# A change to a kernel

A Trainium2 kernel in raw Bass. Each change is traced through the code before it is run; then its result is given, and at the end why.

## The inputs

From the reference program:

~~~python
D_MODEL = 1024
BATCH = 1
SEQ = 256
DEPTH = 2
GRID_W = 64
CTX_LEN = 256
N_MIXERS = 4
HEAD_DIM = 64
ATTN_SCALE = HEAD_DIM ** -0.5
ROPE_THETA = 10000.0
NORM_EPS = 1e-6
Q_BLOCK = 128
N_MOD = 6
DA_HEADS = D_MODEL // (2 * HEAD_DIM)
NA_HEADS = D_MODEL // HEAD_DIM
NA_ROWS_MAX = 8
NA_COLS = 16
LRU_WIDTH = D_MODEL
LRU_BLOCK = 256
LRU_BLOCKS = LRU_WIDTH // LRU_BLOCK
LRU_CONV = 4
LRU_C = 8.0
GQA_Q_HEADS = D_MODEL // HEAD_DIM
GQA_KV_HEADS = GQA_Q_HEADS // 4
D_FF = 4 * D_MODEL
N_FOX = 6
N_DSA = 5
N_SB = 5
N_IDX_HEADS = 8
IDX_DIM = 64
TOPK_MAX = 256
N_MEM = 256
N_CA_HEADS = 4
CA_HEAD_DIM = 128
D_FF_2 = 2816
N_BRANCH = 3
HALF_STEP = 0.5
FGATE_BIAS_OFFSET = 3.0
FOX_W = N_FOX * HEAD_DIM
DSA_W = N_DSA * HEAD_DIM
SB_W = N_SB * HEAD_DIM
CA_W = N_CA_HEADS * CA_HEAD_DIM
IN_SPLITS = (3 * FOX_W, N_FOX, 3 * DSA_W, N_IDX_HEADS * IDX_DIM, IDX_DIM, N_IDX_HEADS, 3 * SB_W, N_BRANCH * D_MODEL)
_drawn_inputs = setup_inputs
def setup_inputs(seed=0):
    out = dict(first_inputs(seed))
    for name, value in second_inputs(seed + 1).items():
        if name != "x":
            out[name + "_2"] = value
    return out
def setup_inputs(seed=0):
    import zlib
    import numpy as np
    out = dict(_drawn_inputs(seed))
    spreads = {}
    factors = {'norm1_g': 6.374,
     'norm2_g': 3.005,
     'a_q_norm_g': 8.0,
     'a_k_norm_g': 8.0,
     'a_lambda_q1': 4.54,
     'a_lambda_k1': 5.833,
     'a_lambda_q2': 4.504,
     'a_lambda_k2': 5.464,
     'a_subln_g': 5.749,
     'b_q_norm_g': 8.0,
     'b_k_norm_g': 8.0,
     'b_rpb': 8.0,
     'ffn1_norm_2': 4.157,
     'mix_norm_2': 2.883,
     'b_fgate_2': 49.704,
     'ca_norm_2': 8.0,
     'mem_norm_2': 8.0,
     'ffn2_norm_2': 5.457,
     'final_norm_2': 7.895}
    for name, (base, spread) in spreads.items():
        noise = np.random.default_rng([zlib.crc32(name.encode()), seed]).standard_normal(out[name].shape)
        drawn = base * np.exp(spread * noise) if base else spread * noise
        out[name] = jnp.asarray(drawn.astype(out[name].dtype))
    for name, factor in factors.items():
        out[name] = (out[name] * factor).astype(out[name].dtype)
    return out
~~~

## The kernel

This version passes the check below. Parts that the changes do not touch are left out, as marked.

~~~python
import math
from contextlib import ExitStack
import numpy as np
import concourse.bass as bass
from concourse import mybir
F32 = mybir.dt.float32
F32R = mybir.dt.float32r
I32 = mybir.dt.int32
ALU = mybir.AluOpType
ACT = mybir.ActivationFunctionType
P = 128
D = 1024
KT = D // P
S = 256
CTX = slice(0, S)
LAT = slice(S, 2 * S)
ALL = slice(0, 2 * S)
DEPTH = 2
HEAD = 64
GRID_W = 64
FF1 = 4 * D
FF2 = 2816
N_MOD = 6
# ... lines 24 to 32 left out
RPB_R, RPB_C = 2 * NA_ROWS_MAX - 1, 2 * NA_COLS - 1
N_FOX, N_DSA, N_SB, N_IDX = 6, 5, 5, 8
# ... lines 35 to 50 left out
RING = 3
SPLIT = 2
# ... lines 53 to 68 left out
def constant_pack():
# ... lines 70 to 111 left out
    half = HEAD // 2
# ... lines 113 to 121 left out
        assert key not in self.where, key
# ... lines 123 to 127 left out
    def nth(self, key):
        return self.where[key] + 1
# ... lines 130 to 137 left out
    def more(self, sem, n=1):
        self.count[sem.name] = self.count.get(sem.name, 0) + n
        return self.count[sem.name]
# ... lines 141 to 147 left out
def head_norm(i, lag):
    h, rest = divmod(i - lag, 4)
    return h if rest == 0 and 0 <= h < DA_HEADS else None
def stick_step(i, lag):
    h, rest = divmod(i - lag, 2)
# ... lines 153 to 172 left out
def program(nc, I, out):
    ctx = ExitStack()
    with ctx:
        start = (nc.sbuf_base + 31) // 32 * 32
        here, where = [start], {}
        ctx.enter_context(nc.sbuf_tensor("arena", [P, ARENA // 4], F32))
# ... lines 179 to 187 left out
        def sem(name):
            sems[name] = ctx.enter_context(nc.semaphore(name))
            return sems[name]
        XT = place("XT", [P, KT, 2 * S])
        HTh = place("HTh", [P, KT, 2 * S], F32R)
        HTl = place("HTl", [P, KT, 2 * S], F32R)
# ... lines 194 to 205 left out
        MOD = place("MOD", [P, DEPTH, N_MOD * KT, 2])
        AM = place("AM", [P, 2, KT, 2])
        gq = place("gq", [P, 6])
        lamt = place("lamt", [P, 8])
        bfg = place("bfg", [P, DEPTH, N_FOX])
        RS = place("RS", [P, 2 * S])
        RM = place("RM", [P, S])
        XQ = place("XQ", [P, 2, 2 * S])
        T12 = place("T12", [P, 2, S])
        T1, T2 = T12[:, 0, :], T12[:, 1, :]
        NT = T12[:, :, :].rearrange("p a b -> p (a b)")
        Lb = place("Lb", [P, 4, 512])
        Pb = place("Pb", [P, 6, 512])
        PT = place("PT", [P, 2, 512])
        TMP = place("TMP", [P, 2, 512])
# ... lines 221 to 224 left out
        rs = place("rs", [P, 3, 2])
        rr = place("rr", [P, 3, 2])
# ... lines 227 to 261 left out
        M = G[:, 0:KT, :]
# ... lines 263 to 269 left out
        def bias_rows(c):
            out = []
            for t in range(2):
                for r in range(2):
                    at = 4 * c * RPB_R * RPB_C + (NA_ROWS_MAX - 1 - 2 * t - r) * RPB_C + NA_COLS - 1
                    for h in range(4):
                        src = bass.AP(tensor=I["b_rpb"].tensor, offset=at + h * RPB_R * RPB_C - (GRID_W - 1),
                                      ap=[[1, GRID_W], [RPB_C, S // GRID_W], [1, GRID_W]])
                        dst = bias[c][(1 - r) * GRID_W:(2 - r) * GRID_W, t, h, :].rearrange("p (a b) -> p a b", b=GRID_W)
                        out.append((dst, src))
            return out
# ... lines 281 to 283 left out
        O_AT = {"fox": 0, "dsa": 3, "sb": 6, "near": 0, "mem": 0}
# ... lines 285 to 287 left out
        a_full, a_free = sem("a_full"), sem("a_free")
        v_full, v_free = sem("v_full"), sem("v_free")
        A, V = Pool(pa, a_full, a_free), Pool(pv, v_full, v_free)
# ... lines 291 to 296 left out
        lo_ready = sem("lo_ready")
# ... lines 298 to 305 left out
        bias_late = [sem(f"bias_late{i}") for i in range(2)]
        bias_ok = sem("bias_ok")
        c_zero = sem("c_zero")
        c_ready = sem("c_ready")
        sq_ready = sem("sq_ready")
        h_ready = sem("h_ready")
# ... lines 312 to 317 stand in the diff
        lam_p = sem("lam_p")
        lam_e = sem("lam_e")
        pos_in = sem("pos_in")
        fb_ready = sem("fb_ready")
        ang_ok = sem("ang_ok")
# ... lines 323 to 328 stand in the diff
        z_dif = sem("z_dif")
        silu_ready = sem("silu_ready")
        log_ready = sem("log_ready")
# ... lines 332 to 340 left out
        blocks = []
# ... lines 342 to 350 left out
        def columns_of_modulation(m):
            layer, n = later_modulation(m)
            return I["w_mod"][layer], n * 256
        def first_weights(i):
            w = I["a_w_qkv" if i == 0 else "b_w_qkv"][0]
            if i == 0:
# ... lines 357 to 359 left out
                for n in range(12):
                    if n < 11:
                        columns(w, (n + 1) * 256, 256)
                    for src, c in later[2 * n:2 * n + 2] if n < 8 else later[8 + n:9 + n]:
                        columns(src, c, 256, False)
                for src, c in later[QK_MOD:]:
                    columns(src, c, 256, False)
# ... lines 367 to 372 stand in the diff
                    by_columns(I["w_mlp1"][i], c * n, (c + 1) * n)
                if c:
                    by_columns(I["w_mlp2"][i][(c - 1) * n:c * n], 0, D, SLOT // CHUNK)
        def ffn_weights(gu, down):
# ... lines 377 to 379 left out
            half = FF2 // 2
            for n in range(KT):
                for r in range(2):
                    columns(down[r * half:(r + 1) * half], n * P, P)
# ... lines 384 to 390 left out
        def second_weights(l):
# ... lines 392 to 409 left out
            head_out(I["w_sb_out_2"][l], N_SB, slice(HEAD, P))
            by_columns(I["w_out_2"][l], 0, D)
            by_columns(I["ca_w_kv_2"][l], 0, 2 * CA_W)
# ... lines 413 to 418 stand in the diff
            second_weights(l)
        splits = [i for i, b in enumerate(blocks) if b[0]]
        raws = [i for i, b in enumerate(blocks) if not b[0]]
        def loaded(i):
            return 16 * sum(len(blocks[j][3]) for j in range(i % RING, i + 1, RING))
        def halves_of(i):
            _, tiles, width, parts = blocks[i]
# ... lines 426 to 464 left out
        for name, key in (("norm1", "norm1_g"), ("norm2", "norm2_g"), ("bmod", "b_mod"), ("ffn1", "ffn1_norm_2"),
                          ("mix", "mix_norm_2"), ("ca", "ca_norm_2"), ("mem", "mem_norm_2"), ("ffn2", "ffn2_norm_2"),
                          ("subln", "a_subln_g")):
            put_rows(name, I[key].rearrange("l (k p) -> (l k) p", p=P))
        put_rows("final", I["final_norm_2"].rearrange("(k p) -> k p", p=P))
        for name, key in (("aq", "a_q_norm_g"), ("ak", "a_k_norm_g"), ("bq", "b_q_norm_g"), ("bk", "b_k_norm_g")):
# ... lines 471 to 479 left out
        def _(pe):
# ... lines 481 to 528 left out
            def ht(cols_):
                return lambda k: (HTh[:, k, cols_], HTl[:, k, cols_])
# ... lines 531 to 534 left out
            def linear(pool, key, n0, offsets, x, N, ready=False, rows=lambda k: slice(0, P), tile_ready=lo_ready):
                wh, wl = split_slot()
                tiles = wh.shape[1]
                def weight(k, c):
                    return wh[rows(k), k, c:c + P], wl[rows(k), k, c:c + P]
# ... lines 540 to 546 left out
            def side_by_side(keys, N, tiles, weight, x, tile_ready=lo_ready):
                banks = []
                for pool, key in keys:
                    if pool.taken():
                        pe.wait_ge(pool.free, pool.taken())
                    banks.append(pool.take(key))
                for k in range(tiles):
                    pe.wait_ge(tile_ready, seen.more(tile_ready))
                    for j, (pool, key) in enumerate(keys):
                        m = passes(banks[j][:, 0:N], weight(k, j), x(k), k == 0, k == tiles - 1)
                        if k == tiles - 1:
                            m.then_inc(pool.full, 1)
# ... lines 559 to 570 left out
            def norm(key, tcols):
                N = tcols.stop - tcols.start
                group(A, key, lambda b: b[:, 0:N],
                      [(C("ones")[:, 0:P], squares(k)[:, 0:N], lambda: pe.wait_ge(sq_ready, seen.more(sq_ready)))
                       for k in range(KT)])
# ... lines 576 to 619 left out
            def next_modulation(n):
                if n < LATER_MOD:
                    condition_rows(A, ("modr", n))
                if n:
                    pe.wait_ge(a_free, A.nth(("modr", n - 1)))
                    if A.taken():
                        pe.wait_ge(a_free, A.taken())
# ... lines 627 to 630 left out
            def attention(tag, kind, todo, scores, values, dv, o_rows, also=lambda i: None):
                for i in range(len(todo) + 3):
# ... lines 633 to 642 left out
                    if 0 <= i - 2 < len(todo):
                        u = i - 2
                        n = todo[u][2] // P
                        pe.wait_ge(pn_ready, seen.more(pn_ready))
                        if A.taken():
                            pe.wait_ge(a_free, A.taken())
                        b = A.take((tag, "T", u))
                        src = Pb[:, u % 3 * 2, :]
                        for t in range(n):
                            turn(b[:, t * P:(t + 1) * P], src[:, t * P:(t + 1) * P], a_full if t == n - 1 else None)
                    if i >= 3:
                        u = i - 3
                        h, qt, nk = todo[u]
                        pe.wait_ge(a_free, A.nth((tag, "T", u)))
# ... lines 657 to 664 left out
            def near_attention(tag):
                for s in range(len(NEAR_STEPS) + 3):
                    if s < len(NEAR_STEPS):
                        pair, t = NEAR_STEPS[s]
                        for m in range(2):
                            if V.taken():
                                pe.wait_ge(v_free, V.taken())
                            mm(V.take((tag, "S", s, m))[:, 0:512], Qn[sub(m), pair, t * P:(t + 1) * P],
# ... lines 673 to 679 stand in the diff
                            for k in range(4):
                                turn(b[:, k * P:(k + 1) * P], Pb[:, (s - 2) % 3 * 2 + m, k * P:(k + 1) * P],
                                     a_full if k == 3 else None)
                    if s >= 3:
                        pair, t = NEAR_STEPS[s - 3]
                        pe.wait_ge(a_free, A.nth((tag, "T", s - 3, 1)))
# ... lines 686 to 694 left out
            def first_layer(i):
                if i == 0:
                    modulation(0)
                else:
                    norm(("n1", i), ALL)
                tiles = qk_tiles(i)
                order = len(tiles)
                for j in range(order + 2):
                    if j < order:
                        if j % 2 == 0:
                            wh, wl = split_slot()
                            at = state["block"]
                        c = tiles[j][1]
# ... lines 708 to 717 stand in the diff
                            used(A, ("qk", i, j), at)
                    if 0 <= j - 1 < order:
                        c = tiles[j - 1][1]
                        n = c.stop - c.start
                        pe.wait_ge(a_free, A.nth(("qk", i, j - 1)))
# ... lines 723 to 725 left out
                    if j >= 2 and i == 0:
                        pe.wait_ge(qn_ready, seen.more(qn_ready))
                        group(V, ("qr", i, j - 2), lambda b: b[:, 0:S], [(C("pairs"), tiles[j - 2][0][:, LAT], None)])
# ... lines 729 to 734 left out
                if i == 0:
                    pe.wait_ge(q_ready, seen.more(q_ready, order))
                    todo = units("diff")
                    pe.wait_ge(a_free, A.nth((("v", i, 3), 3)))
# ... lines 739 to 753 left out
                    src = ht(ALL)
                else:
                    pe.wait_ge(qn_ready, seen.more(qn_ready, order))
                    pe.wait_ge(a_free, A.nth((("v", i, 3), 3)))
# ... lines 758 to 760 left out
                    src = quarters(lambda k: O_AT["near"] + k)
# ... lines 762 to 764 left out
                for c in range(FF1 // P // CHUNK + 1):
# ... lines 766 to 773 left out
                    if c:
                        pe.wait_ge(lo_ready, seen.more(lo_ready, CHUNK))
# ... lines 776 to 779 left out
            def ffn(l, which):
                tag = ("f", l, which)
                for j in range(FF2 // P):
                    wh, wl = split_slot()
                    keys = [(V, (tag, "g", j)), (V, (tag, "u", j))]
                    def weight(k, s):
                        return wh[:, k, s * P:(s + 1) * P], wl[:, k, s * P:(s + 1) * P]
# ... lines 787 to 794 left out
                half = FF2 // P // 2
# ... lines 796 to 964 left out
            for t in range(2):
                for half in range(2):
                    if A.taken():
                        pe.wait_ge(a_free, A.taken())
# ... lines 969 to 973 left out
        def _(act):
            seen = Seen()
            steps = [0]
            def step(ins):
                steps[0] += 1
                ins.then_inc(act_step, 1)
                act.wait_ge(act_step, steps[0])
            qn_base = [0]
            prepared = [0]
            def prepare(parts=(0, 1)):
                p = prepared[0]
                if p == len(splits):
                    return
                prepared[0] += parts[-1]
                i = splits[p]
                if parts[0] == 0:
                    act.wait_ge(w_ready[i % RING], loaded(i))
                    if p >= SPLIT:
                        full, value = done[splits[p - SPLIT]]
                        act.wait_ge(full, value)
                for half in parts:
                    for rows, a, b in halves_of(i)[half]:
                        ins = nc.scalar.activation(Wh[rows, p % SPLIT, a:b], ring[rows, i % RING, a:b], ACT.Copy)
                    ins.then_inc(w_hi, 1)
            def rounded(hi, t):
                act.wait_ge(t_ready, seen.more(t_ready))
                nc.scalar.activation(hi, t, ACT.Copy).then_inc(hi_ready, 1)
            def square(k, tcols, source):
                act.wait_ge(v_free, V.nth(source))
                nc.scalar.activation(squares(k)[:, 0:tcols.stop - tcols.start], XT[:, k, tcols], ACT.Square).then_inc(sq_ready, 1)
# ... lines 1004 to 1017 left out
            def inverse_root(root, mean, sums, count):
# ... lines 1019 to 1021 left out
                nc.scalar.activation(root, root, ACT.Exp, scale=-0.5).then_inc(a_free, 1)
            def shifted(shift, tcols, layer):
                for k in range(KT):
                    act.wait_ge(t_ready, seen.more(t_ready))
                    for half, w in halves(tcols):
                        ins = nc.scalar.activation(HTh[:, k, half], TMP[:, k % 2, half], ACT.Identity,
                                                   bias=MOD[:, layer, shift * KT + k, w:w + 1])
                    ins.then_inc(hi_ready, 1)
            def norm(key, tcols, root, shift=None, mean=XQ[:, 0, :], split=False, layer=0, rest=False):
                N = tcols.stop - tcols.start
                act.wait_ge(a_full, A.nth(key))
                b = A.bank(key)
                inverse_root(root[:, 0:N], mean[:, 0:N], b[:, 0:N], D)
# ... lines 1035 to 1042 stand in the diff
            def halves(tcols):
                return [x for x in ((CTX, 1), (LAT, 0)) if tcols in (x[0], ALL)]
            def copy(key, dst, src, scale=1.0, func=ACT.Copy):
                act.wait_ge(a_full, A.nth(key))
                b = A.bank(key)
                nc.scalar.activation(dst, src(b), func, scale=scale).then_inc(a_free, 1)
            def next_modulation(n):
                if n < LATER_MOD:
                    copy(("modr", n), modtwo[:, n % 2, :], lambda b: b[:, 0:256])
                if n:
                    act.wait_ge(a_full, A.nth(("modt", n - 1)))
                    b = A.bank(("modt", n - 1))
                    layer, block = later_modulation(n - 1)
                    for j in range(2):
                        t = 2 * block + j
                        ins = nc.scalar.activation(MOD[:, layer, t, :], b[:, 2 * j:2 * j + 2], ACT.Identity,
                                                   bias=col("bmod", layer * N_MOD * KT + t))
                    ins.then_inc(a_free, 1)
            def attention(tag, kind, todo, also=lambda i: None, after=lambda i: None):
                maps = 2 if kind == "diff" else 1
                for i in range(len(todo) + 2):
                    if i < len(todo):
                        n = todo[i][2]
                        for m in range(maps):
                            act.wait_ge(v_free, V.nth((tag, "S", i, m)))
                            nc.scalar.activation(Pb[:, i % 3 * 2 + m, 0:n], Lb[:, i % 2 * 2 + m, 0:n], ACT.Exp,
                                                 bias=nm[:, i % 2, m:m + 1], scale=-1.0,
                                                 accum_out=rs[:, i % 3, m:m + 1]).then_inc(p_ready, 1)
# ... lines 1071 to 1076 left out
            def near_attention(tag):
                for s in range(len(NEAR_STEPS) + 2):
                    if s < len(NEAR_STEPS):
                        for m in range(2):
                            act.wait_ge(v_free, V.nth((tag, "S", s, m)))
                            nc.scalar.activation(Pb[:, s % 3 * 2 + m, :], Lb[:, s % 2 * 2 + m, :], ACT.Exp,
                                                 bias=nm[:, s % 2, m:m + 1], scale=-1.0,
                                                 accum_out=rs[:, s % 3, m:m + 1]).then_inc(p_ready, 1)
# ... lines 1085 to 1087 left out
            def first_layer(i):
                if i == 0:
                    log_exp_table()
                    for k in range(KT):
                        square(k, ALL, ("x", k))
                    norm(("n1", i), ALL, RS)
                    for _ in range(SPLIT):
# ... lines 1095 to 1103 stand in the diff
                        act.wait_ge(a_full, A.nth(("qk", i, t)))
                        b = A.bank(("qk", i, t))
                        made = backward(b[:, 0:n]) if i and t < KT else b[:, 0:n]
                        nc.scalar.activation(dst[:, 0:n], made, ACT.Copy)
                        nc.scalar.activation(SQ[:, t % 2, 0:n], made, ACT.Square).then_inc(a_free, 1)
                        if t % 2:
                            prepare()
                    if j >= 1:
                        c = tiles[j - 1][1]
                        n = c.stop - c.start
                        act.wait_ge(a_full, A.nth(("qs", i, j - 1)))
                        b = A.bank(("qs", i, j - 1))
                        if j >= 3:
                            act.wait_ge(qn_ready, qn_base[0] + j - 2)
                        inverse_root(RQ[:, (j - 1) % 2, 0:n], XQ[:, (j - 1) % 2, 0:n], b[:, 0:n], HEAD)
                    if i == 0 and j < len(tiles):
                        next_modulation(j)
                qn_base[0] += len(tiles)
                for n in range(4):
                    for t in range(4):
                        copy((("v", i, n), t), Va[:, t, n * 256:(n + 1) * 256], lambda b: b[:, 0:256])
# ... lines 1125 to 1128 left out
                if i == 0:
                    todo = units("diff")
                    def head_norms(step_):
# ... lines 1132 to 1136 left out
                        if h is not None:
                            act.wait_ge(a_full, A.nth(("os", i, h)))
                            b = A.bank(("os", i, h))
                            inverse_root(RQ[:, h % 2, :], XQ[:, h % 2, :], b[:, 0:512], P)
# ... lines 1141 to 1147 left out
                        if h is not None:
                            rounded(HTh[:, h, :], TMP[:, h % 2, :])
                    attention(("att", i), "diff", todo, head_norms)
                    for step_ in range(len(todo) + 2, HEAD_NORM_STEPS):
# ... lines 1152 to 1160 stand in the diff
                    square_block(("o", i), n, 2, tc)
                norm(("n2", i), tc, RS, 3, layer=i, rest=True)
                for c in range(FF1 // P // CHUNK + 1):
                    if i == DEPTH - 1 and c == MEMORY_CHUNK + 1:
                        for k in range(KT):
                            square(k, CTX, ("m", k))
                        norm(("nm",), CTX, RM, None, SQ[:, 0, :])
                    if c < FF1 // P // CHUNK:
                        if c >= 2:
                            act.wait_ge(v_full, V.nth((("dn", i, c - 2), KT - 1)))
                        for j in range(CHUNK):
                            copy((("up", i), c * CHUNK + j), XQ[:, j % 2, 0:N], lambda b: b[:, 0:N], 1.0, ACT.Relu)
# ... lines 1173 to 1253 left out
                pairs_of((tag, "qk"), [x[:, t, :] for x, t in pair_tiles(q, k)], lambda j: SCALE if j < 3 else 1.0)
# ... lines 1255 to 1334 left out
            src = [I[x][0].rearrange("(t p) d -> p t d", p=P) for x in ("ctx", "x")]
# ... lines 1336 to 1359 left out
        def _(dve):
            seen = Seen()
            steps = [0]
            v = nc.vector
            def step(ins):
                steps[0] += 1
                ins.then_inc(dve_step, 1)
                dve.wait_ge(dve_step, steps[0])
            def halves(tcols):
                return [x for x in ((CTX, 1), (LAT, 0)) if tcols in (x[0], ALL)]
            def copy_in(key, dst, src, lo=None):
                dve.wait_ge(v_full, V.nth(key))
                b = V.bank(key)
                ins = v.tensor_copy(dst, src(b))
                if lo is not None:
                    step(ins)
                    ins = v.tensor_tensor(lo, src(b), dst.bitcast(F32), ALU.subtract)
                ins.then_inc(v_free, 1)
            prepared = [0]
            def prepare(parts=(0, 1)):
                p = prepared[0]
                if p == len(splits):
                    return
                prepared[0] += parts[-1]
                i = splits[p]
                for half in parts:
                    dve.wait_ge(w_hi, 2 * p + half + 1)
                    for rows, a, b in halves_of(i)[half]:
                        ins = v.tensor_tensor(Wl[rows, p % SPLIT, a:b], ring[rows, i % RING, a:b],
                                              Wh[rows, p % SPLIT, a:b].bitcast(F32), ALU.subtract)
                    ins.then_inc(w_split, 1)
            def rest(hi, lo, t):
# ... lines 1392 to 1434 left out
            def newton(r, x, t):
                step(v.scalar_tensor_tensor(t, r, -0.5, r, ALU.mult, ALU.mult))
                step(v.tensor_tensor(t, t, x, ALU.mult))
                step(v.scalar_tensor_tensor(r, t, 1.5, r, ALU.add, ALU.mult))
# ... lines 1439 to 1441 left out
            def normed(terms, shift):
                for k in range(KT + 1):
                    if k < KT:
                        for half, gain, r in terms:
                            ins = v.scalar_tensor_tensor(TMP[:, k % 2, half], XT[:, k, half], gain(k), r, ALU.mult, ALU.mult)
                        ins.then_inc(t_ready, 1)
                    if k:
                        j = k - 1
                        dve.wait_ge(hi_ready, seen.more(hi_ready))
                        for half, _, _ in terms:
                            t, hi = TMP[:, j % 2, half], HTh[:, j, half].bitcast(F32)
                            ins = v.scalar_tensor_tensor(HTl[:, j, half], t, shift(j, half), hi, ALU.add, ALU.subtract)
                        ins.then_inc(lo_ready, 1)
                        dve.wait_ge(lo_ready, seen.more(lo_ready))
# ... lines 1456 to 1467 left out
            def norm(key, name, k0):
                root(key, RS, S)
                normed_quarters(LAT, lambda k: col(name, k0 + k), RS[:, 0:S], X_AT)
# ... lines 1471 to 1481 left out
            def residual(keys, factor, tiles=range(KT), per_block=0):
                for k in tiles:
                    dve.wait_ge(v_full, V.nth(keys(k)))
                    b = V.bank(keys(k))
                    v.scalar_tensor_tensor(XT[:, k, LAT], b[:, 0:S], factor, XT[:, k, LAT],
                                           ALU.mult, ALU.add).then_inc(v_free, 1)
# ... lines 1488 to 1492 left out
            def attention(tag, kind, todo, mask, scale, o_dst, also=lambda i: None):
                maps = 2 if kind == "diff" else 1
                for i in range(len(todo) + 3):
                    if i < len(todo):
                        n = todo[i][2]
                        for m in range(maps):
# ... lines 1499 to 1501 left out
                            v.tensor_tensor_reduce(Lb[:, i % 2 * 2 + m, 0:n], b[:, 0:n], mask(*todo[i]), -scale, -NEG,
                                                   ALU.add, ALU.min, nm[:, i % 2, m:m + 1]).then_inc(v_free, 1)
                    if 0 <= i - 1 < len(todo):
# ... lines 1505 to 1509 left out
                        if maps == 1:
                            v.tensor_scalar(p0, p0, rr[:, u % 3, 0:1], None, ALU.mult).then_inc(pn_ready, 1)
                        else:
                            step(v.tensor_tensor(rr[:, u % 3, 1:2], rr[:, u % 3, 1:2], lamt[:, 5:6], ALU.mult))
                            step(v.tensor_scalar(p0, p0, rr[:, u % 3, 0:1], None, ALU.mult))
                            v.scalar_tensor_tensor(p0, Pb[:, u % 3 * 2 + 1, 0:n], rr[:, u % 3, 1:2], p0,
                                                   ALU.mult, ALU.add).then_inc(pn_ready, 1)
# ... lines 1517 to 1523 left out
            def near_attention(tag):
                for s in range(len(NEAR_STEPS) + 3):
                    if s < len(NEAR_STEPS):
# ... lines 1527 to 1529 left out
                        for m in range(2):
# ... lines 1531 to 1535 left out
                            step(v.tensor_tensor_reduce(Lb[:, at, CTX], b[:, CTX], zeros(S), -1.0, -NEG,
                                                        ALU.add, ALU.min, first))
                            v.tensor_tensor_reduce(Lb[:, at, LAT], b[:, LAT], bias[h // 4][:, t, h % 4, :], -1.0, first,
# ... lines 1539 to 1545 stand in the diff
                        copy_in((tag, "O", s - 3), quarter(HTh, j)[:, t * P:(t + 1) * P],
                                lambda b: backward(b[:, 0:P]), quarter(HTl, j)[:, t * P:(t + 1) * P])
            def two_heads(at):
                def place_of(h, t):
                    r, q = sub(h), slice(t * P, (t + 1) * P)
                    return r, quarter(HTh, at + h // 2)[r, q], quarter(HTl, at + h // 2)[r, q]
                return place_of
            def rotated(x, m, key, cos, sin):
                step(v.tensor_tensor(T1[0:m, :], x, cos[0:m, :], ALU.mult))
                dve.wait_ge(v_full, V.nth(key))
                b = V.bank(key)
                v.tensor_tensor(T2[0:m, :], b[0:m, 0:S], sin[0:m, :], ALU.mult).then_inc(v_free, 1)
                dve.wait_ge(v_free, V.nth(key))
                v.tensor_tensor(x, T1[0:m, :], T2[0:m, :], ALU.add).then_inc(q_ready, 1)
                dve.wait_ge(q_ready, seen.more(q_ready))
            def first_layer(i):
                if i == 0:
                    modulation()
# ... lines 1564 to 1579 stand in the diff
                        x, c, which = tiles[j]
                        n = c.stop - c.start
                        if j % 2:
                            prepare()
                        r = RQ[:, j % 2, 0:n]
                        dve.wait_ge(a_free, A.nth(("qs", i, j)))
                        newton(r, XQ[:, j % 2, 0:n], NT[:, 0:n])
                        g = gq[:, 2 * i + (which == "k"):2 * i + (which == "k") + 1]
                        v.scalar_tensor_tensor(x[:, 0:n], x[:, 0:n], g, r, ALU.mult, ALU.mult).then_inc(qn_ready, 1)
                        dve.wait_ge(qn_ready, seen.more(qn_ready))
                    if i == 0 and j >= 1:
                        rotated(tiles[j - 1][0][:, LAT], P, ("qr", i, j - 1), C("cos"), C("sin"))
                for _ in range(4 if i else 2):
                    prepare()
                if i == 0:
                    todo = units("diff")
                    def head_norms(step_):
                        h = head_norm(step_, 10)
                        if h is not None:
                            r = RQ[:, h % 2, :]
                            dve.wait_ge(a_free, A.nth(("os", i, h)))
# ... lines 1601 to 1613 left out
                    dve.wait_ge(a_free, A.nth(("modt", LATER_MOD - 1)))
# ... lines 1615 to 1622 left out
                for c in range(FF1 // P // CHUNK + 1):
# ... lines 1624 to 1627 left out
                    if c < FF1 // P // CHUNK:
                        for j in range(CHUNK):
                            key = (("up", i), c * CHUNK + j)
                            t = TMP[:, j % 2, 0:N]
                            dve.wait_ge(a_free, A.nth(key))
                            v.tensor_tensor(t, XQ[:, j % 2, 0:N], XQ[:, j % 2, 0:N], ALU.mult).then_inc(t_ready, 1)
# ... lines 1634 to 1643 left out
            def scaled(name, l, k):
                v.tensor_scalar(TMP[:, k % 2, 0:S], XT[:, k, LAT], col(name, l * KT + k), None, ALU.mult).then_inc(t_ready, 1)
# ... lines 1646 to 1701 left out
            def merge(l, br, blocks_=range(2)):
                dve.wait_ge(g_ready, 3 * l + br + 1)
                for n in [4 * c + j for c in blocks_ for j in range(4)]:
# ... lines 1705 to 1707 left out
                    dst = M[:, n, :] if br == 0 else T12[:, n % 2, :]
# ... lines 1709 to 1719 left out
            def mixer(l):
# ... lines 1721 to 1725 left out
                for t in range(2):
                    dve.wait_ge(a_free, A.nth((("fv", l, 1), t)))
                    ins = v.tensor_tensor(fga[:, t, :], fga[:, t, :], bfg[:, l, :], ALU.add)
# ... lines 1729 to 1742 left out
                def index(n):
                    for t, h in index_steps(n):
# ... lines 1745 to 1748 left out
                        if h == 0:
                            ins = v.tensor_scalar(s, x, wix[:, t, h:h + 1], None, ALU.mult)
                        else:
                            ins = v.scalar_tensor_tensor(s, x, wix[:, t, h:h + 1], s, ALU.mult, ALU.add)
# ... lines 1753 to 1757 left out
                for j in range(3):
                    prepare()
                    if j == 0:
                        copy_in(("cum", l), cum, lambda b: b[0:N_FOX, 0:S])
                        dve.wait_ge(v_free, V.nth(("cum", l)))
                        for h in range(N_FOX):
                            ins = v.tensor_scalar(cumh[:, h, :], cum, C("ident")[0:N_FOX, h:h + 1], None, ALU.mult)
# ... lines 1765 to 1811 left out
                dve.wait_ge(a_free, A.nth((("g", l), GATE_TILES - 1)))
# ... lines 1813 to 1859 left out
            root(("fin",), RS, S)
            for k in range(KT):
                v.scalar_tensor_tensor(HTf[:, k, LAT], XT[:, k, LAT], col("final", k), RS[:, 0:S],
                                       ALU.mult, ALU.mult).then_inc(h_ready, 1)
        @block.gpsimd
        def _(pool):
# ... lines 1866 to 1871 stand in the diff
            for j, name in enumerate(("a_lambda_q1", "a_lambda_k1", "a_lambda_q2", "a_lambda_k2")):
                pool.dma_start(lamv[:, j, :], spread(I[name], [[1, HEAD]])).then_inc(small_in, 16)
# ... lines 1874 to 1879 stand in the diff
                pool.wait_ge(bias_in, (c + 1) * 16 * 16)
                for n in range(8):
# ... lines 1882 to 1890 stand in the diff
                    for n in range(s % 4 * 2, s % 4 * 2 + 2):
                        mask_columns(2 + s // 4, n)
            pool.wait_ge(v_free, V.nth((("att", 1), "O", len(NEAR_STEPS) - 1)))
            pool.dma_start(posi[:, :], spread(I["positions_2"], [[1, S]])).then_inc(pos_in, 16)
            pool.dma_start(memtok[:, :, :], I["mem_2"][0].rearrange("(t p) d -> p t d", p=P)).then_inc(mem_in, 16)
            for l in range(DEPTH):
                for step_ in range(STICK_STEPS):
                    h = stick_step(step_, 3)
                    if h is not None:
                        z = Z[:, h % 3, :]
                        pool.wait_ge(z_dif, l * N_SB + h + 1)
                        nc.gpsimd.tensor_tensor(z, z, C("before"), ALU.mult).then_inc(z_one, 1)
                    h = stick_step(step_, 6)
                    if h is not None:
                        w = TMP[:, h % 2, :]
                        pool.wait_ge(z_exp, l * N_SB + h + 1)
                        nc.gpsimd.tensor_tensor(w, w, C("before"), ALU.mult).then_inc(z_att, 1)
                for n in range(KT):
                    pool.wait_ge(m_hi, l * KT + n + 1)
                    nc.gpsimd.tensor_tensor(quarter(HTl, M_AT[n]), TMP[:, n % 2, 0:S],
                                            quarter(HTh, M_AT[n]).bitcast(F32), ALU.subtract).then_inc(m_ready, 1)
        @block.sync
        def _(sp):
            sp.dma_start(con[:, 0:P], I["pack"][:, 0:P]).then_inc(ident_in, 16)
            sp.dma_start(rowc[0:KT, 0, :], I["c"].rearrange("l (k p) -> (l k) p", p=P)).then_inc(cond_in, 16)
            sp.dma_start(rowc[KT:2 * KT, 0, :], I["c_ctx"].rearrange("(k p) -> k p", p=P)).then_inc(cond_in, 16)
            for i, (_, tiles, width, parts) in enumerate(blocks):
                if i >= RING:
                    if blocks[i - RING][0]:
                        sp.wait_ge(w_split, 2 * (splits.index(i - RING) + 1))
                    else:
                        full, value = done[i - RING]
                        sp.wait_ge(full, value)
# ... lines 1924 to 1929 stand in the diff
_INS = ["x", "c", "ctx", "c_ctx", "norm1_g", "norm2_g", "w_mod", "b_mod", "w_mlp1", "w_mlp2", "a_w_qkv", "a_q_norm_g",
        "a_k_norm_g", "a_lambda_q1", "a_lambda_k1", "a_lambda_q2", "a_lambda_k2", "a_subln_g", "a_w_o", "b_w_qkv",
        "b_q_norm_g", "b_k_norm_g", "b_rpb", "b_w_o", "mem_2", "positions_2", "ffn1_norm_2", "ffn1_w_gu_2",
# ... lines 1933 to 1950 left out
~~~

## The check

Each version is built for the chip and then run in the instruction-level simulator with its race detector on. The run must end, and the outputs must be finite and agree with the reference within bounds. A version can fail by a data race, a semaphore race, a deadlock, NaN or inf, wrong values, a read of memory that it has not written, or a refusal by the build. The simulator fills memory that was never written with NaN and refuses most reads of bytes that still belong to an earlier tile. The race detector takes semaphore waits and drains, with what follows from them, as order. Queue order serves between TensorE's matmuls and transposes, except in the row-tile case below; on another engine it does not order a compute instruction's write after an earlier compute instruction's read, whatever the distance. It also counts as data races, when nothing orders them, two engines on one PSUM bank and 32-partition quadrant, reads included; two matmuls from different row tiles of one tiling mode into one bank and quadrant; and two Pool instructions in which different Q7 cores both read or both write the same 16 partitions, the cores being counted from each operand's start partition. A wait on an engine's compute instruction covers its earlier compute instructions. Most reads of SBUF or PSUM bytes last written under another tensor's name are refused, padding included.

## Change 1, to the kernel above

~~~diff
--- before.py
+++ after.py
@@ -312,6 +312,7 @@
         qn_ready = sem("qn_ready")
         q_ready = sem("q_ready")
         rr_ready = sem("rr_ready")
+        dv_ready = sem("dv_ready")
         p_ready = sem("p_ready")
         pn_ready = sem("pn_ready")
         o_sq = sem("o_sq")
@@ -323,6 +324,11 @@
         rope_ok = sem("rope_ok")
         fe_ready = sem("fe_ready")
         f_ready = sem("f_ready")
+        am_ready = sem("am_ready")
+        pool_step = sem("pool_step")
+        ct_ready = sem("ct_ready")
+        ch_rounded = sem("ch_rounded")
+        cl_ready = sem("cl_ready")
         ix_used = sem("ix_used")
         ch_ready = sem("ch_ready")
         g_ready = sem("g_ready")
@@ -367,6 +373,8 @@
             else:
                 by_columns(w, 0, 3 * D)
             by_columns(I["a_w_o" if i == 0 else "b_w_o"][0], 0, D)
+            if i == 1:
+                late_bias.append(len(blocks))
             n = CHUNK * P
             for c in range(FF1 // n + 1):
                 if c < FF1 // n:
@@ -413,6 +421,7 @@
             by_columns(I["ca_w_q_2"][l], 0, CA_W)
             by_columns(I["ca_w_o_2"][l], 0, D, 512)
             ffn_weights(I["ffn2_w_gu_2"][l], I["ffn2_w_down_2"][l])
+        late_bias = []
         for i in range(DEPTH):
             first_weights(i)
         for l in range(DEPTH):
@@ -673,7 +682,8 @@
                                Ka[sub(m), pair, 0:512], True, True, v_full)
                     if 0 <= s - 2 < len(NEAR_STEPS):
                         for m in range(2):
-                            pe.wait_ge(pn_ready, seen.more(pn_ready))
+                            ready = pn_ready if m else dv_ready
+                            pe.wait_ge(ready, seen.more(ready))
                             if A.taken():
                                 pe.wait_ge(a_free, A.taken())
                             b = A.take((tag, "T", s - 2, m))
@@ -708,10 +718,10 @@
                         n = c.stop - c.start
                         def weight(k, f):
                             return wh[:, k, f * P:(f + 1) * P], wl[:, k, f * P:(f + 1) * P]
-                        if i and j == KT:
-                            pe.wait_ge(lo_ready, seen.more(lo_ready, KT))
                         if j == 0:
                             side_by_side([(A, ("qk", i, 0)), (A, ("qk", i, 1))], n, KT, weight, ht(c))
+                        elif i and j == KT:
+                            side_by_side([(A, ("qk", i, j))], n, KT, lambda k, f: weight(k, j % 2), ht(c), cl_ready)
                         elif j > 1:
                             group3(A, ("qk", i, j), lambda b: b[:, 0:n], [(weight(k, j % 2), ht(c)(k)) for k in range(KT)])
                         if j % 2:
@@ -1035,8 +1045,7 @@
                 if rest:
                     prepare((1,))
                 if shift is not None:
-                    for part in (LAT, CTX) if key == ("n1", 1) else (tcols,):
-                        shifted(shift, part, layer)
+                    shifted(shift, LAT if key == ("n1", 1) else tcols, layer)
                 elif split:
                     for k in range(KT):
                         rounded(quarter(HTh, X_AT + k), TMP[:, k % 2, 0:S])
@@ -1095,9 +1104,12 @@
                         prepare()
                     shifted(0, ALL, i)
                 else:
-                    norm(("n1", i), ALL, RS, 0, layer=i, rest=True)
+                    norm(("n1", i), ALL, RS, 0, mean=PT[:, 1, :], layer=i, rest=True)
                 tiles = qk_tiles(i)
                 for j in range(len(tiles) + 1):
+                    if i and 1 <= j <= KT:
+                        act.wait_ge(ct_ready, j)
+                        nc.scalar.activation(HTh[:, j - 1, CTX], TMP[:, (j - 1) % 2, CTX], ACT.Copy).then_inc(ch_rounded, 1)
                     for t in ((0, 1) if j == 0 else (j,) if 1 < j < len(tiles) else ()):
                         dst, c, _ = tiles[t]
                         n = c.stop - c.start
@@ -1152,9 +1164,6 @@
                         head_norms(step_)
                     N, tc = 512, ALL
                 else:
-                    for c in (2, 3):
-                        for dst, src in bias_rows(c):
-                            nc.scalar.dma_start(dst, src).then_inc(bias_late[c - 2], 16)
                     near_attention(("att", i))
                     N, tc = S, LAT
                 for n in range(4):
@@ -1539,7 +1548,10 @@
                                                    ALU.add, ALU.min, nm[:, s % 2, m:m + 1]).then_inc(v_free, 1)
                     if 0 <= s - 1 < len(NEAR_STEPS):
                         dve.wait_ge(p_ready, seen.more(p_ready, 2))
-                        v.reciprocal(rr[:, (s - 1) % 3, :], rs[:, (s - 1) % 3, :]).then_inc(rr_ready, 1)
+                        u = (s - 1) % 3
+                        v.reciprocal(rr[:, u, :], rs[:, u, :]).then_inc(rr_ready, 1)
+                        dve.wait_ge(rr_ready, seen.more(rr_ready))
+                        v.tensor_scalar(Pb[:, 2 * u, :], Pb[:, 2 * u, :], rr[:, u, 0:1], None, ALU.mult).then_inc(dv_ready, 1)
                     if s >= 3:
                         pair, t = NEAR_STEPS[s - 3]
                         j = O_AT["near"] + pair
@@ -1564,16 +1576,14 @@
                     gains(0, 0)
                 else:
                     gains(1, 0, 1)
+                    v.tensor_copy(gq[:, 5:6], gq[:, 4:5]).then_inc(am_ready, 1)
                 if i == 0:
                     norm_mod(("n1", i), ALL, 0, i)
                 else:
                     dve.wait_ge(a_free, A.nth(("n1", i)))
-                    for part in (LAT, CTX):
-                        newton(RS[:, part], XQ[:, 0, part], NT[:, part])
-                        normed([(part, lambda k: AM[:, 0, k, int(part == CTX):int(part == CTX) + 1], RS[:, part])],
-                               lambda k, half: MOD[:, i, k, int(half == CTX):int(half == CTX) + 1])
-                        if part == LAT:
-                            prepare((1,))
+                    newton(RS[:, LAT], PT[:, 1, LAT], NT[:, LAT])
+                    normed([(LAT, lambda k: AM[:, 0, k, 0:1], RS[:, LAT])], lambda k, half: MOD[:, i, k, 0:1])
+                    prepare((1,))
                 tiles = qk_tiles(i)
                 for j in range(len(tiles) + 1):
                     if j < len(tiles):
@@ -1866,6 +1876,32 @@
             def mask_columns(c, n):
                 x = bias[c][:, n // 4, n % 4, :]
                 nc.gpsimd.tensor_tensor(x, x, C("ncol"), ALU.add).then_inc(bias_ok, 1)
+            steps = [0]
+            def step(ins):
+                steps[0] += 1
+                ins.then_inc(pool_step, 1)
+                pool.wait_ge(pool_step, steps[0])
+            def context_norm():
+                r, x, t = RS[:, CTX], PT[:, 1, CTX], PT[:, 0, CTX]
+                g = nc.gpsimd
+                pool.wait_ge(am_ready, 1)
+                pool.wait_ge(a_free, A.nth(("n1", 1)))
+                step(g.tensor_tensor(t, r, r, ALU.mult))
+                step(g.tensor_tensor(t, t, x, ALU.mult))
+                step(g.tensor_scalar(t, t, -0.5, 1.5, ALU.mult, ALU.add))
+                step(g.tensor_tensor(r, r, t, ALU.mult))
+                for k in range(KT + 1):
+                    if k < KT:
+                        u = TMP[:, k % 2, CTX]
+                        if k >= 2:
+                            pool.wait_ge(cl_ready, k - 1)
+                        step(g.tensor_tensor(u, XT[:, k, CTX], r, ALU.mult))
+                        g.tensor_scalar(u, u, AM[:, 0, k, 1:2], MOD[:, 1, k, 1:2], ALU.mult, ALU.add).then_inc(ct_ready, 1)
+                    if k:
+                        j = k - 1
+                        pool.wait_ge(ch_rounded, k)
+                        g.tensor_tensor(HTl[:, j, CTX], TMP[:, j % 2, CTX], HTh[:, j, CTX].bitcast(F32),
+                                        ALU.subtract).then_inc(cl_ready, 1)
             nc.gpsimd.memset(cT, 0.0).then_inc(c_zero, 1)
             for tile, p0, n, lo, hi, src in row_loads:
                 pool.dma_start(rowt[p0:p0 + n, tile, lo:hi], src).then_inc(rows_in, 16)
@@ -1874,6 +1910,7 @@
             pool.dma_start(bfg[:, :, :], spread(I["b_fgate_2"], [[N_FOX, DEPTH], [1, N_FOX]])).then_inc(small_in, 16)
             pool.wait_ge(const_in, 16)
             pool.wait_ge(v_free, V.nth((("dn", 0, FF1 // P // CHUNK - 1), KT - 1)))
+            context_norm()
             for c in range(2):
                 for dst, src in bias_rows(c):
                     pool.dma_start(dst, src).then_inc(bias_in, 16)
@@ -1882,9 +1919,8 @@
                     mask_columns(c, n)
             for s in range(len(NEAR_STEPS)):
                 pool.wait_ge(rr_ready, s + 1)
-                for m in range(2):
-                    p = Pb[:, s % 3 * 2 + m, :]
-                    nc.gpsimd.tensor_scalar(p, p, rr[:, s % 3, m:m + 1], None, ALU.mult).then_inc(pn_ready, 1)
+                p = Pb[:, s % 3 * 2 + 1, :]
+                nc.gpsimd.tensor_scalar(p, p, rr[:, s % 3, 1:2], None, ALU.mult).then_inc(pn_ready, 1)
                 if s in (0, 4):
                     pool.wait_ge(bias_late[s // 4], 16 * 16)
                 if s < 8:
@@ -1924,6 +1960,11 @@
                 slot = ring[:, i % RING, 0:tiles * width].rearrange("p (t n) -> p t n", n=width)
                 for t0, m, c0, n, rows, src in parts:
                     sp.dma_start(slot[rows, t0:t0 + m, c0:c0 + n], src).then_inc(w_ready[i % RING], 16)
+                if i in late_bias:
+                    sp.wait_ge(a_full, A.nth((("v", 1, 3), 3)))
+                    for c in (2, 3):
+                        for dst, src in bias_rows(c):
+                            sp.dma_start(dst, src).then_inc(bias_late[c - 2], 16)
             sp.wait_ge(a_free, A.nth(("out", 1, 1)))
             sp.dma_start(out[0].rearrange("(t p) d -> p t d", p=P), otok[:, :, :]).then_inc(out_done, 16)
             sp.wait_ge(out_done, 16)
~~~

### Trace

1. Hunks in order.
- Semaphores `dv_ready`, `am_ready`, `pool_step`, `ct_ready`, `ch_rounded`, `cl_ready` are added.
- `late_bias` records the index of the first MLP block of layer 1.
- PE near attention: map 0 waits `dv_ready`, map 1 waits `pn_ready`.
- PE `first_layer`: the `lo_ready` wait for 8 at `j == KT` goes; that tile becomes `side_by_side` with `cl_ready`.
- ACT: `shifted` covers LAT only for ("n1", 1); the mean moves from XQ to `PT[:, 1, :]`; eight Copy instructions write HTh CTX; the 32 bias DMAs leave.
- DVE near: scales Pb map 0. DVE `first_layer`: a marker copy on gq, then LAT only.
- Pool: `context_norm` on RS, PT, TMP, XT, AM, MOD, HTh, HTl; near scaling only for map 1.
- SP: the 32 bias DMAs of c = 2, 3, after the late block.

2. Counts for LAT. DVE `normed` gives `t_ready` 8, ACT `shifted` answers `hi_ready` 8, DVE gives `lo_ready` 8. PE takes 8 in `side_by_side` at `j == 0`. The other 8 of each disappeared with the CTX part, and PE's second wait for KT with them. DVE's `prepare((1,))` still follows the LAT loop, as ACT's stands before `shifted`. The counts agree.

3. Does the context handshake turn? Pool k=0: writes `TMP[:, 0, CTX]`, `ct_ready` 1. k=1: TMP slot 1, `ct_ready` 2, then waits `ch_rounded` 1, subtracts j=0, `cl_ready` 1. k=2: waits `cl_ready` 1, rewrites slot 0. That subtraction waited `ch_rounded` 1, so ACT's read of slot 0 is also over. k=7: waits `cl_ready` 6. k=8: waits `ch_rounded` 8, `cl_ready` 8. ACT at j waits `ct_ready` j and writes HTh tile j-1, for j = 1 to 8. No cycle here; each read after a write on Pool is carried by `step` or by ct to ch and back.

4. Can PE and ACT block each other? PE at j=8 waits `cl_ready` 1..8, one before each k's matmuls, before ("qk", 1, 8) can raise a_full. ACT at j=8 issues its eighth Copy before waiting a_full of that tile. ACT reaches j=8 after ("qs", 1, 6), which PE issues at j=7. PE issues ("qs", 1, 7) after qk 8, and ACT asks for it after qk 8. It turns.

5. PE call: `side_by_side([(A, ("qk", i, j))], n, KT, lambda k, f: weight(k, j % 2), ht(c), cl_ready)`. Arguments fit the signature; N is 512 for a key tile, one bank; f becomes 0 for j=8. Are tiles 0..7 free of CTX? The old code waited for CTX only at `j == KT`, and `backward` is applied for `t < KT`; the query tiles are LAT. Tiles 9 to 15 and V follow the eight `cl_ready` waits on PE. Closed.

6. Sources of `context_norm`. RS and `PT[:, 1, :]` are written by `inverse_root`, whose last Exp raises a_free; Pool waits `A.nth(("n1", 1))`. DVE's Newton uses RS LAT, PT slot 1 LAT and NT; Pool uses RS CTX, PT slot 1 CTX and slot 0 CTX. No bytes are shared. Pool's TMP is CTX, DVE's is LAT. AM comes from `gains(1, 0, 1)` on DVE, covered by `am_ready`. MOD layer 1 comes from ACT; DVE waited `("modt", LATER_MOD - 1)` before, so the marker carries it. XT CTX is final after the dn residual, on which Pool waits. The arithmetic is r(1.5 - 0.5 x r²), then XT·r·gain + shift: the same function as before.

7. Why move the mean? ACT writes `XQ[:, 0, 0:n]` at j=1, while Pool may still be in its Newton step; PT keeps them apart. PT's next use is near attention, after PE's V tiles, hence after `cl_ready` 8. Its layer 0 readers precede the dn chain. The next writer of RS CTX is the n2 norm, also behind that chain. Earlier readers of HTh, HTl and TMP lie before v_free of the last dn and a_free of n1. Closed.

8. Operands on Pool are all SBUF. `tensor_scalar` takes two [P, 1] scalars, both F32, so the shared-dtype condition that the Trainium skill gives for the Vector engine would hold too. HTl as F32R output from Pool already occurs in the `m_ready` line. All operands start at partition 0, so the Q7 cores keep their own partitions.

9. The marker `v.tensor_copy(gq[:, 5:6], gq[:, 4:5])`. Is column 4 written, and column 5 idle? gq is [P, 6]; printed uses take columns 0 to 3. The writers stand in left-out lines. A column 4 never filled would be a read of unwritten memory; the printed lines do not decide this. The chosen direction, 4 into 5, fits a live column 4 and a spare 5.

10. Near attention, s=1: DVE waits both exps of step 0, writes rr slot 0, waits `rr_ready` 1, scales Pb 0, `dv_ready` 1. Pool waits `rr_ready` 1 and scales Pb 1, `pn_ready` +1. PE at s=2 takes one of each. Does `seen` on DVE start at zero for `rr_ready`? Pool's absolute `s + 1` requires that no earlier increments exist, so yes. s=4: DVE rewrites rr slot 0, read last for step 0. The p_ready of step 3 comes through v_free, v_full and PE's S of step 3, issued after T of step 0 with both ready waits. Both readers are covered, and the same chain covers ACT's rewrite of Pb 0 and 1. Closed.

11. SP DMAs: can SP reach them before near attention needs them? With the 256-wide blocks that the qk pairs and the four V groups imply, layer 1 has qk 0..7, V 8..11, w_o 12..15 and MLP 16. SP loads 16 once block 13 is split (RING 3). DVE prepares 2..9 on the eight odd tiles, given SPLIT blocks ahead, and `range(4 if i else 2)` brings 10..13 before attention. Block 13 needs done[11], the V projection, not attention. ACT's matching four calls fall in lines left out, but DVE's passing counts need them. SP then waits a_full of the last V tile, already behind it, and issues 16 DMAs per semaphore, meeting Pool's `16 * 16`. No cycle.

12. Does the new issuer lose an order for bias[2] and bias[3]? PE's last V tile covers PE's reads of HTh, HTl and SQ, and through `cl_ready` Pool's and ACT's context writes. ACT's last V copy, which the old place followed, is not covered; it writes Va and reads PSUM. The placement of bias is left out. Bytes last used by the final DVE key normalisation are ordered through SP's wait on `w_split` of block 13, which DVE raises after that normalisation. No printed collision.

13. Delaying bias c = 0, 1 behind `context_norm` only postpones `bias_ok`; nothing in the norm waits for it. Closed.

14. Weighing: no printed line yields a failure. The riskiest access is Pool's rewrite of `TMP[:, k % 2, CTX]`, closed by `pool.wait_ge(cl_ready, k - 1)`. What remains open is gq column 4 and the bias placement. The forecast is a pass.

Verdict before the run: it passes the check (chance of passing: 80 in 100).

### Result

The version passed the check. It also gave the right result on a Trainium2 chip.

## Why change 1 passed

A near version deadlocked:

~~~text
DeadlockException: Deadlock detected!
simulate(): machine quiescent with 18 timeline(s) still parked — deadlock:
  Core 0: PE waits for PL, PL waits for ACT, ACT waits for PE.
  Core 0: PE is stuck at I-4390 (Matmult, kernel.py:518): cl_ready (Se
~~~

From that version to this one:

~~~diff
--- before.py
+++ after.py
@@ -1108,4 +1108,7 @@
                 tiles = qk_tiles(i)
                 for j in range(len(tiles) + 1):
+                    if i and 1 <= j <= KT:
+                        act.wait_ge(ct_ready, j)
+                        nc.scalar.activation(HTh[:, j - 1, CTX], TMP[:, (j - 1) % 2, CTX], ACT.Copy).then_inc(ch_rounded, 1)
                     for t in ((0, 1) if j == 0 else (j,) if 1 < j < len(tiles) else ()):
                         dst, c, _ = tiles[t]
@@ -1126,7 +1129,4 @@
                             act.wait_ge(qn_ready, qn_base[0] + j - 2)
                         inverse_root(RQ[:, (j - 1) % 2, 0:n], XQ[:, (j - 1) % 2, 0:n], b[:, 0:n], HEAD)
-                    if i and 1 <= j <= KT:
-                        act.wait_ge(ct_ready, j)
-                        nc.scalar.activation(HTh[:, j - 1, CTX], TMP[:, (j - 1) % 2, CTX], ACT.Copy).then_inc(ch_rounded, 1)
                     if i == 0 and j < len(tiles):
                         next_modulation(j)
~~~

The weak place is the eighth turn. PE's `elif i and j == KT` call passes `cl_ready`, so `side_by_side` takes eight increments before the last matmul of ("qk", 1, 8) can raise `a_full`. Pool gives the eighth `cl_ready` only after `pool.wait_ge(ch_rounded, k)` with k = 8, and ACT gives that at j = 8.

In this version the Copy stands at the top of ACT's loop body. At j = 8 it waits only for `ct_ready` 8, raises `ch_rounded` to 8, and only then does ACT wait for `a_full` of ("qk", 1, 8). Pool can finish, then PE, then ACT.

The near version put the same lines after `inverse_root`. At j = 8 ACT first waited for `A.nth(("qk", i, t))` with t = 8, and so never issued the eighth Copy. That is the reported ring: "PE waits for PL, PL waits for ACT, ACT waits for PE", with PE stuck at I-4390 on `cl_ready`. The message does not name ACT's own instruction; its wait on ("qk", 1, 8) is the likely one.

The deciding rule: each engine runs its waits in program order, so an increment that another engine needs before it can end a wait must precede that wait.

The trace in hindsight. Step 4 decided it: "ACT at j=8 issues its eighth Copy before waiting a_full of that tile" is exactly where the near version differs.

Step 7 is false at "ACT writes `XQ[:, 0, 0:n]` at j=1, while Pool may still be in its Newton step". At j = 1 ACT first passes `act.wait_ge(ct_ready, j)`, and Pool raises `ct_ready` to 1 only after its four stepped Newton instructions. The overlap was possible in the near order, not here.

Step 9 (gq column 4) and step 12 (bias placement) rested on left-out lines; the pass settles both for the check. Step 5's tile list and step 11's block numbers also rest on left-out lines.

To carry over. When a tile's preparation is split over several engines and consumed inside a software-pipelined loop, check that the last hand-over increment stands before the producer's own wait on the consumer of that same trip.
